# MLP stage start-up: which engine loads and splits the first block of activations, and how the matrix engine waits for them

A Trainium2 kernel in raw Bass, reviewed for correctness before it was run.

## The reference

~~~python
import math
import jax
import jax.numpy as jnp
from jax import lax
import numpy as np
D_MODEL = 1024
BATCH = 1
SEQ = 2048
DEPTH = 1
DEC_BATCH = 1
DEC_SEQ = 32
PAST_LEN = 512
CHUNK = 64
N_META = 16
META_PAD = CHUNK - N_META
DN_HEADS = 8
DN_DK = 64
DN_DV = 64
DN_QK = DN_HEADS * DN_DK
DN_V = DN_HEADS * DN_DV
CONV_W = 4
CONV_CH = 2 * DN_QK + DN_V
SWA_HEADS = 8
SWA_KV = 2
SWA_G = SWA_HEADS // SWA_KV
SWA_HD = 64
WINDOW = 128
WIN_CHUNKS = WINDOW // CHUNK
N_BUCKETS = 32
MAX_DIST = 128
D_FF = 4 * D_MODEL
MIX_WIDTH = DN_V + SWA_HEADS * SWA_HD
OFF_Z = CONV_CH
OFF_A = OFF_Z + DN_V
OFF_B = OFF_A + DN_HEADS
OFF_SQ = OFF_B + DN_HEADS
OFF_SK = OFF_SQ + SWA_HEADS * SWA_HD
OFF_SV = OFF_SK + SWA_KV * SWA_HD
PROJ_WIDTH = OFF_SV + SWA_KV * SWA_HD
DEEP_ALPHA = (2 * DEPTH) ** 0.25
DEEP_BETA = (8 * DEPTH) ** -0.25
LN_EPS = 1e-5
NORM_EPS = 1e-6
kernel_name = 'hybrid_deltanet_swa_streaming_step'
def layer_norm(x, g, b):
    xf = x.astype(jnp.float32)
    mu = jnp.mean(xf, -1, keepdims=True)
    var = jnp.mean(jnp.square(xf - mu), -1, keepdims=True)
    return ((xf - mu) * lax.rsqrt(var + LN_EPS) * g.astype(jnp.float32) + b.astype(jnp.float32)).astype(x.dtype)
def l2_normalize(x):
    return x * lax.rsqrt(jnp.sum(jnp.square(x), -1, keepdims=True) + NORM_EPS)
def t5_bucket(rel):
    half = N_BUCKETS // 2
    max_exact = half // 2
    n = jnp.abs(rel)
    large = max_exact + (jnp.log(jnp.maximum(n, 1).astype(jnp.float32) / max_exact)
                         / math.log(MAX_DIST / max_exact) * (half - max_exact)).astype(jnp.int32)
    large = jnp.minimum(large, half - 1)
    return jnp.where(rel > 0, half, 0) + jnp.where(n < max_exact, n, large)
def rel_bias(table, n_q, n_k, key_offset):
    rel = (jnp.arange(n_k)[None, :] - key_offset) - jnp.arange(n_q)[:, None]
    b = table.astype(jnp.float32)[t5_bucket(rel)]
    return b.reshape(n_q, n_k, SWA_KV, SWA_G).transpose(2, 3, 0, 1)
def short_conv(x, buf, w):
    L = x.shape[1]
    xp = jnp.concatenate([buf.astype(x.dtype), x], axis=1)
    y = sum(xp[:, j:j + L] * w[j] for j in range(CONV_W))
    return jax.nn.silu(y), xp[:, -(CONV_W - 1):]
def gated_delta_rule(q, k, v, g, beta, S0, chunk):
    B, L, H, DK = q.shape
    DV = v.shape[-1]
    n = L // chunk
    def blk(t):
        return jnp.moveaxis(t.reshape((B, n, chunk, H) + t.shape[3:]), 3, 1)
    q, k, v, g, beta = blk(q), blk(k), blk(v), blk(g), blk(beta)
    G = jnp.cumsum(g, axis=-1)
    idx = jnp.arange(chunk)
    causal = idx[:, None] >= idx[None, :]
    strict = idx[:, None] > idx[None, :]
    decay = jnp.exp(jnp.where(causal, G[..., :, None] - G[..., None, :], -jnp.inf))
    kk = jnp.einsum('bhnid,bhnjd->bhnij', k, k)
    A = jnp.where(strict, beta[..., :, None] * kk * decay, 0.0)
    T = A + jnp.eye(chunk, dtype=A.dtype)
    W = lax.linalg.triangular_solve(T, (beta * jnp.exp(G))[..., None] * k,
                                    left_side=True, lower=True, unit_diagonal=True)
    U = lax.linalg.triangular_solve(T, beta[..., None] * v,
                                    left_side=True, lower=True, unit_diagonal=True)
    qk = jnp.einsum('bhnid,bhnjd->bhnij', q, k) * decay
    q_dec = q * jnp.exp(G)[..., None]
    k_dec = k * jnp.exp(G[..., -1:] - G)[..., None]
    g_tot = jnp.exp(G[..., -1])
    def step(S, xs):
        W_c, U_c, qk_c, qd_c, kd_c, gt_c = xs
        u = U_c - jnp.einsum('bhck,bhkv->bhcv', W_c, S)
        o = jnp.einsum('bhck,bhkv->bhcv', qd_c, S) + jnp.einsum('bhij,bhjv->bhiv', qk_c, u)
        S = gt_c[..., None, None] * S + jnp.einsum('bhck,bhcv->bhkv', kd_c, u)
        return S, o
    xs = tuple(jnp.moveaxis(t, 2, 0) for t in (W, U, qk, q_dec, k_dec, g_tot))
    S, o = lax.scan(step, S0, xs)
    o = jnp.moveaxis(jnp.moveaxis(o, 0, 2), 1, 3).reshape(B, L, H, DV)
    return o, S
def deltanet_mixer(proj, conv_buf, S0, w_conv, a_log, dt_bias, norm_w, front_pad, chunk):
    B, L, _ = proj.shape
    f32 = jnp.float32
    qkv, conv_state = short_conv(proj[..., :CONV_CH], conv_buf, w_conv)
    qkv = qkv.astype(f32)
    q = l2_normalize(qkv[..., :DN_QK].reshape(B, L, DN_HEADS, DN_DK)) * DN_DK ** -0.5
    k = l2_normalize(qkv[..., DN_QK:2 * DN_QK].reshape(B, L, DN_HEADS, DN_DK))
    v = qkv[..., 2 * DN_QK:].reshape(B, L, DN_HEADS, DN_DV)
    a = proj[..., OFF_A:OFF_B].astype(f32)
    b = proj[..., OFF_B:OFF_SQ].astype(f32)
    g = -jnp.exp(a_log.astype(f32)) * jax.nn.softplus(a + dt_bias.astype(f32))
    beta = jax.nn.sigmoid(b)
    def pad(t):
        return jnp.pad(t, ((0, 0), (front_pad, 0)) + ((0, 0),) * (t.ndim - 2))
    o, S = gated_delta_rule(pad(q), pad(k), pad(v), pad(g), pad(beta), S0.astype(f32), chunk)
    o = o[:, front_pad:]
    z = proj[..., OFF_Z:OFF_A].astype(f32).reshape(B, L, DN_HEADS, DN_DV)
    o = o * lax.rsqrt(jnp.mean(jnp.square(o), -1, keepdims=True) + NORM_EPS) \
        * norm_w.astype(f32) * jax.nn.silu(z)
    return o.reshape(B, L, DN_V).astype(proj.dtype), conv_state, S.astype(S0.dtype)
def sink_attention(q, k, v, bias, key_valid, sinks):
    s = jnp.einsum('bnqhgd,bnshd->bnhgqs', q, k).astype(jnp.float32) * SWA_HD ** -0.5 + bias
    s = jnp.where(key_valid[None, :, None, None, None, :], s, -jnp.inf)
    sink = jnp.broadcast_to(sinks.astype(jnp.float32).reshape(SWA_KV, SWA_G)[None, None, :, :, None, None],
                            s.shape[:-1] + (1,))
    p = jax.nn.softmax(jnp.concatenate([s, sink], axis=-1), axis=-1)[..., :-1]
    return jnp.einsum('bnhgqs,bnshd->bnqhgd', p.astype(v.dtype), v)
def swa_prompt(proj, bias, key_valid, sinks):
    B, Lr, _ = proj.shape
    L = Lr + META_PAD
    n = L // CHUNK
    span = WIN_CHUNKS * CHUNK
    q = jnp.pad(proj[..., OFF_SQ:OFF_SK], ((0, 0), (META_PAD, 0), (0, 0)))
    q = q.reshape(B, n, CHUNK, SWA_KV, SWA_G, SWA_HD)
    k = proj[..., OFF_SK:OFF_SV].reshape(B, Lr, SWA_KV, SWA_HD)
    v = proj[..., OFF_SV:PROJ_WIDTH].reshape(B, Lr, SWA_KV, SWA_HD)
    pads = ((0, 0), (META_PAD + span, 0), (0, 0), (0, 0))
    kp, vp = jnp.pad(k, pads), jnp.pad(v, pads)
    kb = jnp.concatenate([kp[:, j * CHUNK:j * CHUNK + L].reshape(B, n, CHUNK, SWA_KV, SWA_HD)
                          for j in range(WIN_CHUNKS + 1)], axis=2)
    vb = jnp.concatenate([vp[:, j * CHUNK:j * CHUNK + L].reshape(B, n, CHUNK, SWA_KV, SWA_HD)
                          for j in range(WIN_CHUNKS + 1)], axis=2)
    o = sink_attention(q, kb, vb, bias, key_valid, sinks).reshape(B, L, SWA_HEADS * SWA_HD)
    return o[:, META_PAD:], k[:, -WINDOW:], v[:, -WINDOW:]
def swa_sample(proj, cache_k, cache_v, bias, sinks):
    B, D, _ = proj.shape
    q = proj[..., OFF_SQ:OFF_SK].reshape(B, 1, D, SWA_KV, SWA_G, SWA_HD)
    k = proj[..., OFF_SK:OFF_SV].reshape(B, D, SWA_KV, SWA_HD)
    v = proj[..., OFF_SV:PROJ_WIDTH].reshape(B, D, SWA_KV, SWA_HD)
    kb = jnp.concatenate([cache_k.astype(k.dtype), k], axis=1)[:, None]
    vb = jnp.concatenate([cache_v.astype(v.dtype), v], axis=1)[:, None]
    valid = jnp.ones((1, kb.shape[2]), bool)
    o = sink_attention(q, kb, vb, bias, valid, sinks)
    return o.reshape(B, D, SWA_HEADS * SWA_HD), k, v
def post_sublayers(h, mix, w_o, ln1_g, ln1_b, w_ff1, w_ff2, ln2_g, ln2_b):
    h = layer_norm(DEEP_ALPHA * h + mix @ w_o, ln1_g, ln1_b)
    f = jnp.square(jax.nn.relu(h @ w_ff1)) @ w_ff2
    return layer_norm(DEEP_ALPHA * h + f, ln2_g, ln2_b)
def setup_inputs(seed: int = 0) -> dict:
    key = jax.random.key(seed)
    ks = jax.random.split(key, 24)
    f32 = jnp.float32
    def nrm(k, shape, s):
        return jax.random.normal(k, shape, f32) * s
    cache_len = min(WINDOW, PAST_LEN)
    dt = jnp.exp(jax.random.uniform(ks[10], (DEPTH, DN_HEADS), f32, math.log(1e-3), math.log(1e-1)))
    return {
        'x_prompt': nrm(ks[0], (BATCH, SEQ, D_MODEL), 1.0),
        'x_sample': nrm(ks[1], (DEC_BATCH, DEC_SEQ, D_MODEL), 1.0),
        'state_delta': nrm(ks[2], (DEPTH, DEC_BATCH, DN_HEADS, DN_DK, DN_DV), 0.125),
        'state_conv': nrm(ks[3], (DEPTH, DEC_BATCH, CONV_W - 1, CONV_CH), 1.0),
        'cache_swa_k': nrm(ks[4], (DEPTH, DEC_BATCH, cache_len, SWA_KV, SWA_HD), 1.0),
        'cache_swa_v': nrm(ks[5], (DEPTH, DEC_BATCH, cache_len, SWA_KV, SWA_HD), 1.0),
        'meta_tokens': nrm(ks[6], (N_META, D_MODEL), 1.0),
        'ln_in_g': 1.0 + nrm(ks[7], (D_MODEL,), 0.02),
        'ln_in_b': nrm(ks[8], (D_MODEL,), 0.02),
        'w_in': nrm(ks[9], (DEPTH, D_MODEL, PROJ_WIDTH), D_MODEL ** -0.5),
        'w_conv': nrm(ks[11], (DEPTH, CONV_W, CONV_CH), CONV_W ** -0.5),
        'dn_a_log': jnp.log(jax.random.uniform(ks[12], (DEPTH, DN_HEADS), f32, 1.0, 16.0)),
        'dn_dt_bias': dt + jnp.log(-jnp.expm1(-dt)),
        'dn_norm': 1.0 + nrm(ks[13], (DEPTH, DN_DV), 0.02),
        'swa_sinks': nrm(ks[14], (DEPTH, SWA_HEADS), 0.5),
        'rel_bias_table': nrm(ks[15], (N_BUCKETS, SWA_HEADS), 0.5),
        'w_o': nrm(ks[16], (DEPTH, MIX_WIDTH, D_MODEL), MIX_WIDTH ** -0.5 * DEEP_BETA),
        'ln1_g': 1.0 + nrm(ks[17], (DEPTH, D_MODEL), 0.02),
        'ln1_b': nrm(ks[18], (DEPTH, D_MODEL), 0.02),
        'w_ff1': nrm(ks[19], (DEPTH, D_MODEL, D_FF), D_MODEL ** -0.5),
        'w_ff2': nrm(ks[20], (DEPTH, D_FF, D_MODEL), D_FF ** -0.5 * DEEP_BETA),
        'ln2_g': 1.0 + nrm(ks[21], (DEPTH, D_MODEL), 0.02),
        'ln2_b': nrm(ks[22], (DEPTH, D_MODEL), 0.02),
    }
def reference(x_prompt, x_sample, state_delta, state_conv, cache_swa_k, cache_swa_v,
              meta_tokens, ln_in_g, ln_in_b, w_in, w_conv, dn_a_log, dn_dt_bias, dn_norm,
              swa_sinks, rel_bias_table, w_o, ln1_g, ln1_b, w_ff1, w_ff2, ln2_g, ln2_b):
    B = x_prompt.shape[0]
    D = x_sample.shape[1]
    Wc = cache_swa_k.shape[2]
    span = WIN_CHUNKS * CHUNK
    meta = jnp.broadcast_to(meta_tokens.astype(x_prompt.dtype)[None], (B, N_META, D_MODEL))
    hp = layer_norm(jnp.concatenate([meta, x_prompt], axis=1), ln_in_g, ln_in_b)
    hs = layer_norm(x_sample, ln_in_g, ln_in_b)
    n_blk = (hp.shape[1] + META_PAD) // CHUNK
    key_idx = jnp.arange(n_blk)[:, None] * CHUNK + jnp.arange(span + CHUNK)[None, :] - span
    prompt_key_valid = key_idx >= META_PAD
    bias_prompt = rel_bias(rel_bias_table, CHUNK, span + CHUNK, span)
    bias_sample = rel_bias(rel_bias_table, D, Wc + D, Wc)
    zero_conv = jnp.zeros((B, CONV_W - 1, CONV_CH), state_conv.dtype)
    zero_S = jnp.zeros((B, DN_HEADS, DN_DK, DN_DV), state_delta.dtype)
    p_S, p_conv, p_k, p_v, s_S, s_conv, s_k, s_v = [], [], [], [], [], [], [], []
    for l in range(DEPTH):
        proj = hp @ w_in[l]
        dn_o, conv_new, S_new = deltanet_mixer(proj, zero_conv, zero_S, w_conv[l], dn_a_log[l],
                                               dn_dt_bias[l], dn_norm[l], META_PAD, CHUNK)
        sw_o, k_rows, v_rows = swa_prompt(proj, bias_prompt, prompt_key_valid, swa_sinks[l])
        hp = post_sublayers(hp, jnp.concatenate([dn_o, sw_o], axis=-1), w_o[l],
                            ln1_g[l], ln1_b[l], w_ff1[l], w_ff2[l], ln2_g[l], ln2_b[l])
        p_S.append(S_new); p_conv.append(conv_new); p_k.append(k_rows); p_v.append(v_rows)
        proj = hs @ w_in[l]
        dn_o, conv_new, S_new = deltanet_mixer(proj, state_conv[l], state_delta[l], w_conv[l], dn_a_log[l],
                                               dn_dt_bias[l], dn_norm[l], 0, D)
        sw_o, k_rows, v_rows = swa_sample(proj, cache_swa_k[l], cache_swa_v[l], bias_sample, swa_sinks[l])
        hs = post_sublayers(hs, jnp.concatenate([dn_o, sw_o], axis=-1), w_o[l],
                            ln1_g[l], ln1_b[l], w_ff1[l], w_ff2[l], ln2_g[l], ln2_b[l])
        s_S.append(S_new); s_conv.append(conv_new); s_k.append(k_rows); s_v.append(v_rows)
    y_prompt = hp[:, N_META:]
    y_sample = hs
    return (y_prompt, y_sample, jnp.stack(p_S), jnp.stack(p_conv), jnp.stack(p_k), jnp.stack(p_v),
            jnp.stack(s_S), jnp.stack(s_conv), jnp.stack(s_k), jnp.stack(s_v))
_drawn_inputs = setup_inputs
def setup_inputs(seed=0):
    import zlib
    import numpy as np
    out = dict(_drawn_inputs(seed))
    spreads = {}
    factors = {'meta_tokens': 4.355,
     'dn_norm': 23.134,
     'swa_sinks': 200.0,
     'rel_bias_table': 9.404,
     'ln1_g': 2.746,
     'ln1_b': 2.782,
     'ln2_g': 21.007,
     'ln2_b': 21.484,
     'cache_swa_k': 5.482,
     'cache_swa_v': 4.147}
    for name, (base, spread) in spreads.items():
        noise = np.random.default_rng([zlib.crc32(name.encode()), seed]).standard_normal(out[name].shape)
        drawn = base * np.exp(spread * noise) if base else spread * noise
        out[name] = jnp.asarray(drawn.astype(out[name].dtype))
    for name, factor in factors.items():
        out[name] = (out[name] * factor).astype(out[name].dtype)
    return out
~~~

## The kernel before

This version passed the check below.

Parts that the change does not touch are left out, as marked.

~~~python
from contextlib import ExitStack
import numpy as np
import concourse.bass as bass
import concourse.mybir as mybir
F32 = mybir.dt.float32
F32R = mybir.dt.float32r
ALU = mybir.AluOpType
ACT = mybir.ActivationFunctionType
AX = mybir.AxisListType
P = 128
D_MODEL = 1024
KT = D_MODEL // P
SEQ, N_META, DEC = 2048, 16, 32
TILES = 18
FRAME = TILES * P
FRONT = P - N_META
REAL = N_META + SEQ + DEC
SAMPLE0 = FRONT + N_META + SEQ
HEADS, HD = 8, 64
CONV_W = 4
CONV_UNITS, Z_UNIT, SQ_UNIT, SK_UNIT, SV_UNIT, AB_UNIT = 12, 12, 16, 20, 21, 22
UNITS = 23
FF = 4 * D_MODEL
FT = FF // P
WINDOW = 128
OUT_ROWS = SEQ + DEC
BLOCK = 416
BLOCKS = OUT_ROWS // BLOCK
LN_TILE = BLOCK // 4
N_BUCKETS, MAX_DIST = 32, 128
ALPHA = 2 ** 0.25
LN_EPS, NORM_EPS = 1e-5, 1e-6
MASKED = -1e30
LEVELS = (2, 4, 8, 16, 32)
CHUNK, SPAN = 64, 256
SKEW = 513
HIDING = (0, 1, TILES - 1)
REL = SPAN + P - 1
# ... lines 39 to 61 left out
class Memory:
    def __init__(self, nc, ctx, stage):
        self.nc, self.ctx, self.stage, self.sems = nc, ctx, stage, []
    def sb(self, name, shape, dt=F32):
        return self.ctx.enter_context(self.nc.sbuf_tensor(f"{self.stage}_{name}", shape, dt))
    def ps(self, name, shape=(P, 512)):
        return self.ctx.enter_context(self.nc.psum_tensor(f"{self.stage}_{name}", list(shape), F32))
    def sem(self, name):
        self.sems.append(self.ctx.enter_context(self.nc.semaphore(f"{self.stage}_{name}")))
# ... lines 71 to 83 left out
def project_stage(nc, io):
    with ExitStack() as ctx:
        m = Memory(nc, ctx, "a")
        NB = 420
        NBLK = [(n, min(NB, REAL - n)) for n in range(0, REAL, NB)]
        HIST = CONV_W - 1
        PRE = HIST + N_META + SEQ + HIST + DEC
        SRC_S = HIST + N_META + SEQ
# ... lines 92 to 110 left out
        HB = len(NBLK)
        CHUNK_COLS = 2 * P
        CHUNKS = REAL // CHUNK_COLS
        REST = REAL - CHUNKS * CHUNK_COLS
        with ExitStack() as inner:
# ... lines 116 to 158 left out
            def _(dve):
                dve.memset(eps[:, :], LN_EPS).then_inc(eps_set, 1)
                def statistics(t):
                    p = t.parity
                    dve.wait_ge(x_in[p], t.half * 16 + 16)
                    if t.reaches(2):
                        dve.wait_ge(norm_done, t.n - 1)
# ... lines 166 to 195 left out
            def _(act):
                act.preload_act_table_set("natural_log_exp_and_others")
                act.wait_ge(eps_set, 1)
                def high(t):
                    a, b, cols = columns(t)
                    for g in range(2):
                        act.wait_ge(turned, t.n * 2 + g + 1)
                        src = banks[2 * t.parity + g][:, :].rearrange("p (k c) -> p k c", c=P)[:, :, a:b]
                        act.activation(h_hi[:, 4 * g:4 * g + 4, cols], src, ACT.Copy).then_inc(hi_done, 1)
                def rstd(t):
                    p = t.parity
# ... lines 207 to 210 left out
                def step(t):
# ... lines 212 to 221 left out
                    if not t.loop and t.n == 1:
                        for k in range(2):
                            act.wait_ge(raw_in[k], 16)
                            act.activation(w_hi[:, k, :, :], raw[:, k, :, :], ACT.Copy).then_inc(w_hi_done, 1)
                    if t.parity == 1 and t.reaches(4):
                        evacuate(t.pair - 2)
                def evacuate(j):
                    for p in range(2):
                        act.wait_ge(early_full, j * 2 + p + 1)
                        first = j * CHUNK_COLS + HIST
                        cols = slice(first, first + CHUNK_COLS) if isinstance(j, int) else bass.ds(first, CHUNK_COLS)
                        act.activation(pre[:, p, cols], banks[4 + p][:, 0:CHUNK_COLS], ACT.Copy).then_inc(early_out, 1)
                rstd(Tile(0, 0, False))
                over_tiles(act, step, straight=2)
# ... lines 236 to 238 left out
                for p in range(2):
                    first = HIST + CHUNKS * CHUNK_COLS
                    act.activation(pre[:, p, first:SRC_S], banks[4 + p][:, 0:REST - DEC], ACT.Copy).then_inc(early_out, 1)
                    last = act.activation(pre[:, p, SRC_S + HIST:PRE], banks[4 + p][:, REST - DEC:REST], ACT.Copy)
                last.then_inc(evacuated, 2 * (HB + 1))
                act.wait_ge(raw_in[0], 32)
                act.activation(w_hi[:, 0, :, :], raw[:, 0, :, :], ACT.Copy).then_inc(w_hi_done, 1)
            @block.gpsimd
            def _(pool):
                pool.wait_ge(consts_in, 48)
                def step(t):
                    p = t.parity
                    pool.wait_ge(gain_done, t.n + 1)
                    if t.reaches(2):
                        pool.wait_ge(h_out[p], t.half * 16)
                        pool.wait_ge(turned, t.n * 2 - 2)
                    pool.tensor_tensor(h[:, p, :], normed[:, p, :], shift[:, :], ALU.add).then_inc(h_done, 1)
# ... lines 256 to 320 left out
        GATE_STEPS = 6
# ... lines 322 to 325 left out
        def _(sp):
# ... lines 327 to 334 left out
            def load_conv(u):
                p = u.parity
                at = bass.ds(u.n, 1) if u.loop else slice(u.n, u.n + 1)
                if u.reaches(2):
                    sp.wait_ge(conv_done, u.n - 1)
                    sp.wait_ge(state_out[p], u.half * 32)
                sp.dma_start(taps[:, p, :], io["w_conv"][at].rearrange("o p j -> (o p) j")).then_inc(taps_in[p], 16)
                sp.dma_start(pre[:, p, SRC_S:SRC_S + HIST],
# ... lines 343 to 428 left out
        def _(act):
            def high(u):
                p = u.parity
                act.wait_ge(raw_in[p], u.half * 16 + 16)
                if u.reaches(2):
                    act.wait_ge(product_done, (u.n - 1) * HB)
                act.activation(w_hi[:, p, :, :], raw[:, p, :, :], ACT.Copy).then_inc(w_hi_done, 1)
            def conv_unit(u):
                p = u.parity
                if u.reaches(3):
                    high(u.plus(1))
                if u.reaches(2):
                    act.wait_ge(conv_done, u.n - 1)
                    act.wait_ge(state_out[p], u.half * 32)
                for b in range(HB if u.reaches(2) else 0):
                    act.wait_ge(product_done, u.n * HB + b + 1)
                    for a, e, to in segments(b):
                        at = to - FRONT + HIST + (HIST if to >= SAMPLE0 else 0)
                        act.activation(pre[:, p, at:at + e - a], bank_of(u, b)[:, a:e], ACT.Copy).then_inc(evacuated, 1)
                act.wait_ge(conv_done, u.n + 1)
                if u.reaches(1):
# ... lines 450 to 496 left out
        def _(dve):
# ... lines 498 to 500 left out
            def step(u):
                p = u.parity
                dve.wait_ge(taps_in[p], u.half * 32 + 32)
                dve.wait_ge(evacuated, (u.n + 1) * (HB + 1))
                if u.reaches(1):
# ... lines 506 to 540 left out
def mix_stage(nc, io):
    with ExitStack() as ctx:
# ... lines 543 to 616 left out
        CONST_DMAS = 9
        LOADS = 7
        L = len(LEVELS)
        DELTA, ATTENTION = range(0, 4), range(4, 8)
# ... lines 621 to 623 left out
        def _(sp):
# ... lines 625 to 631 left out
            def load(t):
# ... lines 633 to 645 left out
                for dst, unit, cache in ((keys, SK_UNIT, "cache_k"), (values, SV_UNIT, "cache_v")):
# ... lines 647 to 652 left out
                    sp.dma_start(dst[:, 0:P], before).then_inc(s["tile_in"], 16)
                    sp.dma_start(dst[:, P:SPAN], io["proj"][unit, :, here]).then_inc(s["tile_in"], 16)
                sp.dma_start(gate_rows[:, :], io["gates"][:, here]).then_inc(s["tile_in"], 16)
            def late(t):
# ... lines 657 to 662 left out
            def store(t):
# ... lines 664 to 666 left out
                pass_waits(sp, s["passed"])
                sp.dma_start(io["h1_cols"][:, :, t.span(P)], h1t[:, :, :]).then_inc(s["h1t_out"], 16)
            def store_window(t, k_name, v_name):
                sp.wait_ge(s["tile_in"], by(t, 16 * LOADS))
# ... lines 671 to 722 left out
        def _(pe):
# ... lines 724 to 727 left out
            def front(t):
# ... lines 729 to 788 left out
                scores(t, 1, wide2)
            def scores(t, half, out):
                rows = slice(64 * half, 64 * half + 64)
                for j in range(4):
# ... lines 793 to 952 left out
        def _(dve):
# ... lines 954 to 1064 left out
            def residue(t, g):
                ps, hs = (one1, one2)[g], slice(4 * g, 4 * g + 4)
                dve.wait_ge(s["ks_full"], by(t, 2, g + 1))
                eg = across(e_cum[:, t.parity, hs], HD)
# ... lines 1069 to 1138 left out
            def step(t):
                p, pp = t.plus(-1), t.plus(-2)
                chain, norm = t.reaches(1), t.reaches(2)
                front(t)
                if not chain:
                    level(t, 0, both((split_wo, 0), (split_wo, 1)), both((maxima, t)))
                    level(t, 1, both((split_wo, 2)), both((split_wo, 3)))
# ... lines 1146 to 1150 left out
                level(t, 0, both((residue1, p)), both((maxima, t)))
                level(t, 1, both((update, p)), both((norm_stats, pp)) if norm else nothing)
                level(t, 2, both((new_output, p)), both((sum_squares, p)),
                      both((norm_shift, pp), (norm_gain, pp)) if norm else nothing)
                level(t, 3, both((normalise_o, p)), both((new_state, p), (softmax_sums, t)))
                level(t, 4, both((gate_o, p)), both((scale_attention, t)))
# ... lines 1157 to 1167 left out
        def _(act):
            act.preload_act_table_set("natural_log_exp_and_others")
            act.wait_ge(s["zeroed"], 3)
            def split_wo(pieces):
                for k in pieces:
                    act.wait_ge(s[f"wo_in{k % 2}"], 16 * (k // 2 + 1))
                    act.activation(wo_hi[:, k, :], (x1, h1)[k % 2][:, :], ACT.Copy).then_inc(s["wo_hi_done"], 1)
            def front(t):
                p = t.parity
# ... lines 1177 to 1181 left out
                for g in range(2):
                    hs = slice(4 * g, 4 * g + 4)
                    act.wait_ge(s["ss_full"], by(t, 2, g + 1))
                    act.activation(at[:, hs, :], wide2[:, 512 * g:512 * g + 512].rearrange("p (a c) -> p a c", c=P), ACT.Ln,
# ... lines 1186 to 1198 left out
                act.activation(e_left[:, :], ends[:, 0, :], ACT.Exp).then_inc(s["gate_exps"], 1)
                for half in range(2):
                    rows = slice(64 * half, 64 * half + 64)
                    act.activation(e_end[rows, p, :], ends[rows, 1, 4 * half:4 * half + 4], ACT.Exp).then_inc(s["gate_exps"], 1)
                act.wait_ge(s["qk_scaled"], by(t, 1))
                for g in range(2):
                    copy_inverse(t, g, 0)
                act.wait_ge(s["kv_turned"], by(t, 2))
                for g in range(2):
                    act.activation(v[:, p, 4 * g:4 * g + 4, :], turned_heads(1, g), ACT.Copy).then_inc(s["v_copied"], 1)
            def copy_inverse(t, g, l):
                act.wait_ge(s["m_full"], by(t, 2 * L + 2, 2 * l + g + 1))
                act.activation(mm[:, 4 * g:4 * g + 4, :], heads4(inv[g]), ACT.Copy).then_inc(s["m_done"], 1)
            def probabilities(t, heads):
                act.wait_ge(s["soft_steps"], by(t, 4))
# ... lines 1214 to 1219 left out
            def copy_values(t):
                act.wait_ge(s["vwin_turned"], by(t, 1))
                act.activation(v_rows[:, :, :], one2[:, 0:SPAN].rearrange("p (a c) -> p a c", c=P), ACT.Copy).then_inc(s["vwin_copied"], 1)
            def copy_probs(t):
                for j, ps in ((0, wide1), (1, wide2)):
                    act.wait_ge(s["pt_full"], by(t, 2, j + 1))
                    act.activation(probs_t[:, j, :, :], heads4(ps), ACT.Copy).then_inc(s["pt_copied"], 1)
            def copy_h1(t):
                act.wait_ge(s["h1t_full"], by(t.plus(1), 1))
                act.wait_ge(s["h1t_out"], by(t, 16))
                act.activation(h1t[:, :, :], heads4(wide2), ACT.Copy).then_inc(s["h1t_copied"], 1)
            def square_o(t):
                act.wait_ge(s["o_done"], by(t, 1))
# ... lines 1233 to 1238 left out
            def split_attention(t):
                act.wait_ge(s["attn_mixed"], by(t, 1))
                if t.reaches(1):
                    act.wait_ge(s["wo_full"], by(t.plus(-1), 1))
                act.activation(mix_hi[:, 4:8, :], mixed[:, 4:8, :], ACT.Copy).then_inc(s["mix_hi_done"], 1)
            def split_delta(t):
                act.wait_ge(s["mixd_done"], by(t, 1))
                act.activation(mix_hi[:, 0:4, :], mixed[:, 0:4, :], ACT.Copy).then_inc(s["mix_hi_done"], 1)
            def mix_attention(t):
                act.wait_ge(s["ost_full"], by(t, 1))
                if t.reaches(1):
                    act.wait_ge(s["mix_lo_done"], by(t.plus(-1), 2, 1))
                act.activation(mixed[:, 4:8, :], heads4(one1), ACT.Copy).then_inc(s["attn_mixed"], 1)
            def norm_rstd(t):
                act.wait_ge(s["ln_stats"], by(t, 1))
# ... lines 1254 to 1259 left out
            def step(t):
                p, pp = t.plus(-1), t.plus(-2)
                chain, norm = t.reaches(1), t.reaches(2)
                front(t)
                if chain:
# ... lines 1265 to 1267 left out
                for g in range(2):
                    copy_inverse(t, g, 1)
                if not chain:
                    split_wo(range(2, 4))
                probabilities(t, range(0, 6))
                for g in range(2):
                    copy_inverse(t, g, 2)
                if not chain:
                    split_wo(range(4, 6))
                if norm:
                    norm_rstd(pp)
                probabilities(t, range(6, HEADS))
                if chain:
                    square_o(p)
                for g in range(2):
                    copy_inverse(t, g, 3)
                if not chain:
                    split_wo(range(6, KT))
                if norm:
                    normalise(pp)
                if chain:
# ... lines 1289 to 1295 left out
                for g in range(2):
                    copy_inverse(t, g, 5)
                if norm:
                    copy_h1(pp)
                mix_attention(t)
# ... lines 1301 to 1313 left out
        def _(pool):
# ... lines 1315 to 1321 left out
            def low(t, rows, count):
                at = slice(rows[0], rows[-1] + 1)
                pool.wait_ge(s["mix_hi_done"], by(t, 2, count))
                pool.tensor_tensor(mix_lo[:, at, :], mixed[:, at, :], mix_hi[:, at, :].bitcast(F32), ALU.subtract).then_inc(s["mix_lo_done"], 1)
# ... lines 1326 to 1336 left out
def mlp_stage(nc, io):
    with ExitStack() as ctx:
        m = Memory(nc, ctx, "c")
        UNITS1, UNITS2 = FT, FT
        PER = UNITS1 + UNITS2
        QUARTERS, LN_TILES = 4, 4
        GROUP = UNITS1 // LN_TILES
        TOK = LN_TILE
        BUFFERS = 4
        piece = m.sb("piece", [P, 2, BLOCK])
        h_hi, h_lo = m.sb("h_hi", [P, KT, BLOCK], F32R), m.sb("h_lo", [P, KT, BLOCK], F32R)
        mid_hi, mid_lo = m.sb("mid_hi", [P, FT, BLOCK], F32R), m.sb("mid_lo", [P, FT, BLOCK], F32R)
        positive, square = m.sb("positive", [P, BLOCK]), m.sb("square", [P, 2, BLOCK])
        spare = m.sb("spare", [P, 7])
        raw = m.sb("raw", [P, BUFFERS, KT, P])
        w_hi, w_lo = m.sb("w_hi", [P, 2, KT, P], F32R), m.sb("w_lo", [P, 2, KT, P], F32R)
        out = m.sb("out", [P, KT, BLOCK])
        x, y = m.sb("x", [TOK, 2, D_MODEL]), m.sb("y", [TOK, D_MODEL])
        gain, shift = m.sb("gain", [TOK, D_MODEL]), m.sb("shift", [TOK, D_MODEL])
        ident, eps = m.sb("ident", [P, P]), m.sb("eps", [P, 1])
        stats, mean_var = m.sb("stats", [TOK, LN_TILES, 2, 6]), m.sb("mean_var", [TOK, LN_TILES, 2])
        small = m.sb("small", [TOK, LN_TILES, 3])
        bank1 = [m.ps(f"bank1{p}") for p in range(2)]
        bank2 = [m.ps(f"bank2{p}") for p in range(2)]
        turned = [m.ps(f"turned{p}", (P, D_MODEL)) for p in range(2)]
        first_in = [m.sem(f"first_in{half}") for half in range(2)]
        consts_in, eps_set, passed = m.sem("consts_in"), m.sem("eps_set"), m.sem("passed")
        raw_in = [m.sem(f"raw_in{p}") for p in range(BUFFERS)]
        piece_in = [m.sem(f"piece_in{p}") for p in range(2)]
        w_hi_done, w_lo_done = m.sem("w_hi_done"), m.sem("w_lo_done")
        h_hi_done, h_lo_done = m.sem("h_hi_done"), m.sem("h_lo_done")
        positive_done = m.sem("positive_done")
        product_done, squared = m.sem("product_done"), m.sem("squared")
        mid_hi_done, mid_lo_done = m.sem("mid_hi_done"), m.sem("mid_lo_done")
        res_in = [m.sem(f"res_in{p}") for p in range(2)]
        out_done, out_turned, resid_done = m.sem("out_done"), m.sem("out_turned"), m.sem("resid_done")
        ln_halves, ln_stats, ln_log, ln_rstd = m.sem("ln_halves"), m.sem("ln_stats"), m.sem("ln_log"), m.sem("ln_rstd")
        ln_shift, ln_norm, ln_gain = m.sem("ln_shift"), m.sem("ln_norm"), m.sem("ln_gain")
        y_done, y_out = m.sem("y_done"), m.sem("y_out")
        last_in = [m.sem(f"last_in{i}") for i in range(LN_TILES)]
        last_centred, last_scaled = m.sem("last_centred"), m.sem("last_scaled")
        last_shifted, final_done = m.sem("last_shifted"), m.sem("final_done")
        ctx.callback(m.clear_semaphores)
        block = ctx.enter_context(nc.Block())
        FREE = 4
        counted_ahead = (w_lo_done, product_done, squared, out_done, resid_done, y_done)
        def one(i):
            return slice(i, i + 1) if isinstance(i, int) else bass.ds(i, 1)
        def tokens(first, n):
            return slice(first, first + n) if isinstance(first, int) else bass.ds(first, n)
        def last_rows(i):
            return raw[0:TOK, i, :, :].rearrange("t k n -> t (k n)")
        def over_blocks(engine, step):
            step(0, False, True)
            with engine.Fori(1, BLOCKS - 1) as b:
                step(b, True, True)
            step(BLOCKS - 1, True, False)
        @block.sync
        def _(sp):
            for half in range(2):
                ks = slice(4 * half, 4 * half + 4)
                sp.dma_start(out[:, ks, :], io["h1_cols"][:, ks, P:P + BLOCK]).then_inc(first_in[half], 16)
            def load_constants():
                for dst, src in ((gain, io["ln2_g"].partition_broadcast(TOK)), (shift, io["ln2_b"].partition_broadcast(TOK)),
                                 (ident, io["ident"])):
                    sp.dma_start(dst[:, :], src).then_inc(consts_in, 16)
            def load(u, p, number):
                sp.wait_ge(w_lo_done, FREE + number + 1 - BUFFERS)
                sp.dma_start(raw[:, p, :, :], io["w_ff"][one(u)].rearrange("o p k n -> (o p) k n")).then_inc(raw_in[p], 16)
            def load_piece(b, k, p):
                sp.wait_ge(h_lo_done, b * KT + k - 1)
                sp.dma_start(piece[:, p, :], io["h1_cols"][:, one(k), tokens(P + b * BLOCK, BLOCK)]
                             .rearrange("p o c -> p (o c)")).then_inc(piece_in[p], 16)
            def load_res(b, i, p):
                sp.wait_ge(y_done, FREE + b * LN_TILES + i - 1)
                sp.dma_start(x[:, p, :], io["h1_rows"][tokens(P + b * BLOCK + i * TOK, TOK), :]).then_inc(res_in[p], 16)
            def store(b, i):
                sp.wait_ge(y_done, FREE + b * LN_TILES + i + 1)
                sp.dma_start(io["y"][tokens(b * BLOCK + i * TOK, TOK), :], y[:, :]).then_inc(y_out, 16)
            def step(b, norm, more):
                with sp.Fori(0, LN_TILES // 2) as i2:
                    for p in range(2):
                        i = i2 * 2 + p
                        if norm:
                            load_res(b - 1, i, p)
                        for u in range(GROUP):
                            load(i * GROUP + u, u % BUFFERS, b * PER + i * GROUP + u)
                        if norm:
                            store(b - 1, i)
                if not norm:
                    load_constants()
                with sp.Fori(0, KT // 2) as c2:
                    for c in range(2):
                        if more:
                            load_piece(b + 1, c2 * 2 + c, c)
                        for q in range(QUARTERS):
                            u = c * QUARTERS + q + c2 * 8 + UNITS1
                            load(u, q, b * PER + u)
            over_blocks(sp, step)
            first = (BLOCKS - 1) * BLOCK
            for i in range(LN_TILES):
                sp.wait_ge(w_lo_done, FREE + BLOCKS * PER - BUFFERS + i + 1)
                sp.dma_start(last_rows(i), io["h1_rows"][P + first + i * TOK:P + first + (i + 1) * TOK, :]).then_inc(last_in[i], 16)
            for i in range(LN_TILES):
                if i < LN_TILES - 1:
                    sp.wait_ge(last_shifted, i + 1)
                else:
                    sp.wait_ge(final_done, 1)
                sp.dma_start(io["y"][first + i * TOK:first + (i + 1) * TOK, :], last_rows(i)).then_inc(y_out, 16)
            sp.wait_ge(y_out, 16 * BLOCKS * LN_TILES + 16)
        @block.tensor
        def _(pe):
            def unit(n, place, psum, src_hi, src_lo, start, stop):
                pe.wait_ge(w_lo_done, FREE + n + 1)
                for k in range(KT):
                    last = three_products(pe, psum[:, 0:BLOCK], w_hi[:, place % 2, k, :], w_lo[:, place % 2, k, :],
                                          src_hi[:, k, :], src_lo[:, k, :], start and k == 0, stop and k == KT - 1)
                last.then_inc(product_done, 1)
            def turn(b, i):
                p = i % 2
                pe.wait_ge(out_done, FREE + (b + 1) * KT)
                pe.wait_ge(consts_in, 48)
                pe.wait_ge(resid_done, FREE + b * LN_TILES + i - 1)
                for c in range(KT):
                    last = pe.transpose(turned[p][0:TOK, c * P:c * P + P], out[:, c, i * TOK:i * TOK + TOK], ident[:, :])
                last.then_inc(out_turned, 1)
            def step(b, norm, more):
                pe.wait_ge(h_lo_done, (b + 1) * KT)
                for i in range(LN_TILES):
                    if norm:
                        turn(b - 1, i)
                    with pe.Fori(0, GROUP // BUFFERS) as j:
                        for p in range(BUFFERS):
                            done = b * UNITS1 + i * GROUP + j * BUFFERS + p
                            pe.wait_ge(squared, FREE + done - 1)
                            unit(b * PER + i * GROUP + j * BUFFERS + p, p, bank1[p % 2], h_hi, h_lo, True, True)
                with pe.Fori(0, KT // 2) as c2:
                    for c in range(2):
                        pe.wait_ge(out_done, FREE + b * KT + c2 * 2 + c - 1)
                        for q in range(QUARTERS):
                            pe.wait_ge(mid_lo_done, b * UNITS1 + (q + 1) * KT)
                            unit(b * PER + UNITS1 + c2 * 8 + c * QUARTERS + q, q, bank2[c],
                                 mid_hi[:, q * KT:q * KT + KT, :], mid_lo[:, q * KT:q * KT + KT, :],
                                 q == 0, q == QUARTERS - 1)
            over_blocks(pe, step)
            for i in range(LN_TILES):
                turn(BLOCKS - 1, i)
        @block.gpsimd
        def _(pool):
            with pool.Fori(0, BLOCKS * PER // BUFFERS) as i:
                for p in range(BUFFERS):
                    pool.wait_ge(w_hi_done, i * BUFFERS + p + 1)
                    pool.tensor_tensor(w_lo[:, p % 2, :, :], raw[:, p, :, :], w_hi[:, p % 2, :, :].bitcast(F32),
                                       ALU.subtract).then_inc(w_lo_done, 1)
            for i in range(LN_TILES - 1):
                pool.wait_ge(last_scaled, i + 1)
                pool.tensor_tensor(last_rows(i), last_rows(i), shift[:, :], ALU.add).then_inc(last_shifted, 1)
        @block.scalar
        def _(act):
            act.preload_act_table_set("natural_log_exp_and_others")
            act.wait_ge(eps_set, 1)
            def high(n, fill, p):
                act.wait_ge(raw_in[p], fill * 16 + 16)
                act.wait_ge(product_done, FREE + n - 1)
                act.activation(w_hi[:, p % 2, :, :], raw[:, p, :, :], ACT.Copy).then_inc(w_hi_done, 1)
            def rstd(b, i, p):
                n = b * LN_TILES + i + 1
                act.wait_ge(ln_stats, n)
                act.activation(small[:, p, 0:1], mean_var[:, p, 1:2], ACT.Ln, bias=eps[0:TOK, :]).then_inc(ln_log, 1)
                act.wait_ge(ln_log, n)
                act.activation(small[:, p, 1:2], small[:, p, 0:1], ACT.Exp, scale=-0.5).then_inc(ln_rstd, 1)
            def normalise(b, i, p):
                act.wait_ge(ln_shift, b * LN_TILES + i + 1)
                act.activation(x[:, p, :], x[:, p, :], ACT.Identity, bias=small[:, p, 2:3], scale=small[:, p, 1:2]).then_inc(ln_norm, 1)
            def step(b, norm, more):
                with act.Fori(0, LN_TILES // 2) as i2:
                    for p in range(2):
                        i = i2 * 2 + p
                        for u in range(GROUP):
                            high(b * PER + i * GROUP + u, b * (PER // BUFFERS) + i * (GROUP // BUFFERS) + u // BUFFERS,
                                 u % BUFFERS)
                            if norm and u == 3:
                                rstd(b - 1, i, p)
                                normalise(b - 1, i, p)
                with act.Fori(0, UNITS2 // BUFFERS) as j:
                    for u in range(BUFFERS):
                        high(b * PER + UNITS1 + j * BUFFERS + u, (b * PER + UNITS1) // BUFFERS + j
                             if isinstance(b, int) else b * (PER // BUFFERS) + UNITS1 // BUFFERS + j, u)
            for k in range(KT):
                act.wait_ge(first_in[k // 4], 16)
                act.activation(h_hi[:, k, :], out[:, k, :], ACT.Copy).then_inc(h_hi_done, 1)
            over_blocks(act, step)
            for i in range(LN_TILES):
                rstd(BLOCKS - 1, i, i)
                if i < LN_TILES - 1:
                    act.wait_ge(ln_rstd, (BLOCKS - 1) * LN_TILES + i + 1)
                    act.wait_ge(last_centred, i + 1)
                    act.activation(last_rows(i), last_rows(i), ACT.Identity, scale=small[:, i, 1:2]).then_inc(last_scaled, 1)
        @block.vector
        def _(dve):
            dve.memset(eps[:, :], LN_EPS).then_inc(eps_set, 1)
            for p, ahead in enumerate(counted_ahead):
                dve.memset(spare[:, p:p + 1], 0.0).then_inc(ahead, FREE)
            dve.memset(spare[:, 6:7], 0.0).then_inc(y_out, 16)
            def split_piece(b, k, half, p):
                n = b * KT + k + 1
                dve.wait_ge(piece_in[p], half * 16 + 16)
                dve.tensor_copy(h_hi[:, one(k), :], piece[:, p:p + 1, :]).then_inc(h_hi_done, 1)
                dve.wait_ge(h_hi_done, n)
                dve.tensor_tensor(h_lo[:, one(k), :], piece[:, p:p + 1, :], h_hi[:, one(k), :].bitcast(F32),
                                  ALU.subtract).then_inc(h_lo_done, 1)
            def split_mid(b, f, u):
                p, n = u % 2, b * UNITS1 + f + 1
                dve.wait_ge(product_done, FREE + b * PER + f + 1)
                src = bank1[p][:, 0:BLOCK]
                dve.tensor_scalar(positive[:, :], src, 0.0, None, ALU.max).then_inc(positive_done, 1)
                dve.wait_ge(positive_done, n)
                dve.scalar_tensor_tensor(square[:, p, :], src, 0.0, positive[:, :], ALU.max, ALU.mult).then_inc(squared, 1)
# ... lines 1555 to 1572 left out
            def norm_scale(b, i, p):
                n = b * LN_TILES + i + 1
                dve.wait_ge(ln_norm, n)
                dve.wait_ge(consts_in, 48)
                dve.tensor_tensor(x[:, p, :], x[:, p, :], gain[:, :], ALU.mult).then_inc(ln_gain, 1)
                dve.wait_ge(ln_gain, n)
                dve.wait_ge(y_out, n * 16)
                dve.tensor_tensor(y[:, :], x[:, p, :], shift[:, :], ALU.add).then_inc(y_done, 1)
            def step(b, norm, more):
                with dve.Fori(0, LN_TILES // 2) as i2:
                    for i in range(2):
                        for u in range(GROUP):
                            split_mid(b, i2 * 2 * GROUP + i * GROUP + u, u)
                            if norm and u == 0:
                                dve.wait_ge(res_in[i], ((b - 1) * 2 + i2 + 1) * 16)
                                statistics(b - 1, i2 * 2 + i, i, x[:, i, :], i)
                            if norm and u == 1:
                                norm_shift(b - 1, i2 * 2 + i, i)
                            if norm and u == 2:
                                norm_scale(b - 1, i2 * 2 + i, i)
                with dve.Fori(0, KT // 2) as c2:
                    for c in range(2):
                        if more:
                            dve.wait_ge(product_done, FREE + b * PER + UNITS1)
                            split_piece(b + 1, c2 * 2 + c, b * (KT // 2) + c2, c)
                        dve.wait_ge(product_done, FREE + b * PER + UNITS1 + c2 * 8 + (c + 1) * QUARTERS)
                        dve.tensor_copy(out[:, one(c2 * 2 + c), :], bank2[c][:, 0:BLOCK].unsqueeze(1)).then_inc(out_done, 1)
            for k in range(KT):
                dve.wait_ge(h_hi_done, k + 1)
                dve.tensor_tensor(h_lo[:, k, :], out[:, k, :], h_hi[:, k, :].bitcast(F32), ALU.subtract).then_inc(h_lo_done, 1)
            over_blocks(dve, step)
            for i in range(LN_TILES):
                rows = last_rows(i)
                dve.wait_ge(last_in[i], 16)
                statistics(BLOCKS - 1, i, i % 2, rows, i)
                dve.wait_ge(ln_stats, (BLOCKS - 1) * LN_TILES + i + 1)
                dve.scalar_tensor_tensor(rows, rows, mean_var[:, i, 0:1], gain[:, :], ALU.subtract, ALU.mult).then_inc(last_centred, 1)
            dve.wait_ge(ln_rstd, BLOCKS * LN_TILES)
            dve.wait_ge(last_centred, LN_TILES)
            dve.scalar_tensor_tensor(rows, rows, small[:, i, 1:2], shift[:, :], ALU.mult, ALU.add).then_inc(final_done, 1)
def layout(inputs):
    a = {k: np.asarray(v) for k, v in inputs.items()}
    f = np.float32
    out = {}
    out["x"] = np.concatenate([np.zeros((FRONT, D_MODEL), f), a["meta_tokens"], a["x_prompt"][0], a["x_sample"][0],
                               np.zeros((FRAME - SAMPLE0 - DEC, D_MODEL), f)])
    w = a["w_in"][0]
    off_a, off_b, off_sq = 2048, 2056, 2064
    off_sk, off_sv = 2576, 2704
    cols = [w[:, 0:2048]]
    for t in range(4):
        cols += [w[:, off_sq + 64 * t:off_sq + 64 * t + 64], w[:, off_sq + 256 + 64 * t:off_sq + 320 + 64 * t]]
    cols += [w[:, off_sk:off_sv], w[:, off_sv:off_sv + 128]]
    even_odd = [0, 2, 4, 6, 1, 3, 5, 7]
    cols += [w[:, off_a:off_b][:, even_odd], np.zeros((D_MODEL, 24), f), w[:, off_b:off_sq][:, even_odd],
             np.zeros((D_MODEL, 88), f)]
# ... lines 1629 to 1645 left out
    rel = np.arange(REL) - (SPAN - 1)
    half, exact = N_BUCKETS // 2, N_BUCKETS // 4
    n = np.abs(rel)
    large = exact + (np.log(np.maximum(n, 1).astype(f) / exact) / f(np.log(MAX_DIST / exact)) * f(half - exact)).astype(np.int32)
    bucket = np.where(rel > 0, half, 0) + np.where(n < exact, n, np.minimum(large, half - 1))
    out["one_hot"] = (np.arange(N_BUCKETS)[:, None] == bucket[None, :]).astype(f)
    out["table"] = a["rel_bias_table"]
# ... lines 1653 to 1655 left out
    out["norm_w"] = np.tile(a["dn_norm"][0], 2).reshape(P, 1)
# ... lines 1657 to 1665 left out
SCRATCH = {"skew": (HEADS, P, SKEW), "h1_rows": (FRAME, D_MODEL), "h1_cols": (P, KT, FRAME),
           "h_rows": (FRAME, D_MODEL), "proj": (AB_UNIT, P, FRAME), "gates": (2 * HEADS, FRAME)}
OUTPUTS = {"y": (OUT_ROWS, D_MODEL), "state_prompt": (P, 4, HD), "state_sample": (P, 4, HD), "k_prompt": (P, P), "v_prompt": (P, P),
# ... lines 1669 to 1674 left out
def kernel(**inputs):
# ... lines 1676 to 1679 left out
    io = {name: nc.dram_tensor(f"in_{name}", array.shape, F32, kind="ExternalInput").ap()
          for name, array in arrays.items()}
    for name, shape in SCRATCH.items():
        io[name] = nc.dram_tensor(f"scratch_{name}", shape, F32, kind="Internal").ap()
    for name, shape in OUTPUTS.items():
        io[name] = nc.dram_tensor(f"out_{name}", shape, F32, kind="ExternalOutput").ap()
# ... lines 1686 to 1700 left out
~~~

## The change

The change shortens the start of the MLP stage. The two loads of the first block of `h1_cols` move from the sync queue to the scalar queue, so the sync queue can begin with weights at once. The vector engine now makes both `h_hi` and `h_lo` for that block, which frees the scalar engine to split the first weights. The tensor engine no longer waits for all eight slices before its first product but waits slice by slice inside the first unit.

~~~diff
--- before.py
+++ after.py
@@ -1392,11 +1392,8 @@
                 step(b, True, True)
             step(BLOCKS - 1, True, False)
         @block.sync
         def _(sp):
-            for half in range(2):
-                ks = slice(4 * half, 4 * half + 4)
-                sp.dma_start(out[:, ks, :], io["h1_cols"][:, ks, P:P + BLOCK]).then_inc(first_in[half], 16)
             def load_constants():
                 for dst, src in ((gain, io["ln2_g"].partition_broadcast(TOK)), (shift, io["ln2_b"].partition_broadcast(TOK)),
                                  (ident, io["ident"])):
                     sp.dma_start(dst[:, :], src).then_inc(consts_in, 16)
@@ -1445,11 +1442,13 @@
                 sp.dma_start(io["y"][first + i * TOK:first + (i + 1) * TOK, :], last_rows(i)).then_inc(y_out, 16)
             sp.wait_ge(y_out, 16 * BLOCKS * LN_TILES + 16)
         @block.tensor
         def _(pe):
-            def unit(n, place, psum, src_hi, src_lo, start, stop):
+            def unit(n, place, psum, src_hi, src_lo, start, stop, arriving=False):
                 pe.wait_ge(w_lo_done, FREE + n + 1)
                 for k in range(KT):
+                    if arriving:
+                        pe.wait_ge(h_lo_done, k + 1)
                     last = three_products(pe, psum[:, 0:BLOCK], w_hi[:, place % 2, k, :], w_lo[:, place % 2, k, :],
                                           src_hi[:, k, :], src_lo[:, k, :], start and k == 0, stop and k == KT - 1)
                 last.then_inc(product_done, 1)
             def turn(b, i):
@@ -1460,17 +1459,19 @@
                 for c in range(KT):
                     last = pe.transpose(turned[p][0:TOK, c * P:c * P + P], out[:, c, i * TOK:i * TOK + TOK], ident[:, :])
                 last.then_inc(out_turned, 1)
             def step(b, norm, more):
-                pe.wait_ge(h_lo_done, (b + 1) * KT)
+                if norm:
+                    pe.wait_ge(h_lo_done, (b + 1) * KT)
                 for i in range(LN_TILES):
                     if norm:
                         turn(b - 1, i)
                     with pe.Fori(0, GROUP // BUFFERS) as j:
                         for p in range(BUFFERS):
                             done = b * UNITS1 + i * GROUP + j * BUFFERS + p
                             pe.wait_ge(squared, FREE + done - 1)
-                            unit(b * PER + i * GROUP + j * BUFFERS + p, p, bank1[p % 2], h_hi, h_lo, True, True)
+                            unit(b * PER + i * GROUP + j * BUFFERS + p, p, bank1[p % 2], h_hi, h_lo, True, True,
+                                 arriving=not norm and i == 0 and p == 0)
                 with pe.Fori(0, KT // 2) as c2:
                     for c in range(2):
                         pe.wait_ge(out_done, FREE + b * KT + c2 * 2 + c - 1)
                         for q in range(QUARTERS):
@@ -1492,8 +1493,11 @@
                 pool.wait_ge(last_scaled, i + 1)
                 pool.tensor_tensor(last_rows(i), last_rows(i), shift[:, :], ALU.add).then_inc(last_shifted, 1)
         @block.scalar
         def _(act):
+            for half in range(2):
+                ks = slice(4 * half, 4 * half + 4)
+                act.dma_start(out[:, ks, :], io["h1_cols"][:, ks, P:P + BLOCK]).then_inc(first_in[half], 16)
             act.preload_act_table_set("natural_log_exp_and_others")
             act.wait_ge(eps_set, 1)
             def high(n, fill, p):
                 act.wait_ge(raw_in[p], fill * 16 + 16)
@@ -1521,11 +1525,8 @@
                 with act.Fori(0, UNITS2 // BUFFERS) as j:
                     for u in range(BUFFERS):
                         high(b * PER + UNITS1 + j * BUFFERS + u, (b * PER + UNITS1) // BUFFERS + j
                              if isinstance(b, int) else b * (PER // BUFFERS) + UNITS1 // BUFFERS + j, u)
-            for k in range(KT):
-                act.wait_ge(first_in[k // 4], 16)
-                act.activation(h_hi[:, k, :], out[:, k, :], ACT.Copy).then_inc(h_hi_done, 1)
             over_blocks(act, step)
             for i in range(LN_TILES):
                 rstd(BLOCKS - 1, i, i)
                 if i < LN_TILES - 1:
@@ -1597,8 +1598,10 @@
                             split_piece(b + 1, c2 * 2 + c, b * (KT // 2) + c2, c)
                         dve.wait_ge(product_done, FREE + b * PER + UNITS1 + c2 * 8 + (c + 1) * QUARTERS)
                         dve.tensor_copy(out[:, one(c2 * 2 + c), :], bank2[c][:, 0:BLOCK].unsqueeze(1)).then_inc(out_done, 1)
             for k in range(KT):
+                dve.wait_ge(first_in[k // 4], 16)
+                dve.tensor_copy(h_hi[:, k, :], out[:, k, :]).then_inc(h_hi_done, 1)
                 dve.wait_ge(h_hi_done, k + 1)
                 dve.tensor_tensor(h_lo[:, k, :], out[:, k, :], h_hi[:, k, :].bitcast(F32), ALU.subtract).then_inc(h_lo_done, 1)
             over_blocks(dve, step)
             for i in range(LN_TILES):
~~~

## The check

The check is the build for the chip, then a run in the instruction-level simulator with its race detector on. The run must end, and the outputs must be finite and agree with the reference within bounds. The ways it can end:

A. it passes
B. a data race: two accesses to the same memory (SBUF, PSUM or DRAM) that nothing orders, a PSUM bank conflict among them
C. a semaphore race: a wait that different increments can meet, or an increment or clear that is not ordered with a wait and can change what the wait sees
D. deadlock or hang: instructions wait on each other for ever, whether the build finds the cycle, the simulator stops, or the run times out
E. NaN or inf turns up in an output or on the way
F. wrong values: finite, but they differ from the reference by more than the check allows
G. a read of memory that was never written or still holds another tile's data, or an access out of bounds
H. the build refuses the kernel: no space, an operand or instruction that the hardware rules do not allow, or a check of the builder such as low-precision accumulation
I. the chip stops the program with an error

## The review, before the run

**`out` at start-up.** The scalar queue writes it with `act.dma_start(out[:, ks, :], ...)`, adding 16 to `first_in[half]`. The only readers are now on the vector engine, behind `dve.wait_ge(first_in[k // 4], 16)`. Slices 0–3 map to half 0 and slices 4–7 to half 1, which matches `ks`. Each semaphore gets one increment of 16, so no second DMA can fill the count.

**`out` reused for results.** The first later write is `dve.tensor_copy(out[:, one(c2 * 2 + c), :], bank2...)`, behind a wait on `product_done`. The first unit cannot finish before `h_lo_done` reaches 8. All start-up reads of `out` are therefore complete by then.

**`h_hi` and `h_lo`.** The vector engine writes `h_hi[:, k, :]`, waits `h_hi_done >= k + 1`, then subtracts and increments `h_lo_done`. The same-engine read after write is covered by a semaphore. A tensor wait of `h_lo_done >= k + 1` covers both tensors for slice k, because the subtraction followed the copy's completion. The wait stands before `three_products`, so all three products of that slice are behind it. Slices are disjoint bytes, so the vector engine may write slice k+1 while slice k is read.

**Waits over the loop.** `arriving=not norm and i == 0 and p == 0` holds in step 0 only. `GROUP // BUFFERS` is 2, so the eight waits run on j = 0 and again on j = 1, where they already hold. Units with p = 1 to 3 and i > 0 follow in order on the same engine. Steps 1 to 4 have `norm` true and keep `pe.wait_ge(h_lo_done, (b + 1) * KT)`.

**Counts.** `h_hi_done` and `h_lo_done` each still receive 8 at start-up. `split_piece(1, 0, ...)` expects n = 9 and gets it. `load_piece(1, 0)` waits for 7 and `load_piece(1, 1)` for 8, unchanged. `h_hi_done` is now incremented by one engine alone, which is simpler than before.

**Second fill of `h_hi`.** `split_piece` waits `product_done >= FREE + b * PER + UNITS1`, so every first-layer product has finished reading.

**Deadlock.** The scalar DMAs wait on nothing. The vector engine does its memsets before the start-up loop, so `eps_set` and the counts of 4 are available. The sync engine's first load needs `w_lo_done >= 1`. The first two `high` calls need `product_done` of 3 and 4, both covered. The tensor engine then needs `w_lo_done >= 5` and `h_lo_done >= 1`, and neither depends on a product. There is no cycle.

**PSUM.** A wait inside an accumulation group changes no flags: `start and k == 0` and `stop and k == KT - 1` are untouched. The vector engine touches no bank during the start-up loop.

**Dtype and rules.** `split_piece` already uses `tensor_copy` from F32 into F32R. Both operands are [128, 416]. A difference in rounding from the scalar copy is absorbed, since `h_lo` is computed from the stored `h_hi`. The scalar queue is a hardware-descriptor queue, and the Trainium skill's DMA page allows plain copies from it.

**Least trusted place.** The first action of the scalar engine is now a DMA that reads `h1_cols`, written by the previous stage, overwrites SBUF the previous stage may have used, and increments `first_in`. It depends on the stage boundary and on `clear_semaphores`, whose body is not shown. The earlier version already had the vector engine run `dve.memset(eps[:, :], LN_EPS).then_inc(eps_set, 1)` and the sync engine issue the same load with no wait. The boundary must therefore already order those two engines after the clear and the old buffers. A boundary that left out only the scalar engine is unlikely.

Chances: A 91%, B 3%, C 2%, D 1%, E 0.5%, F 0.5%, G 0.5%, H 1%, I 0.5%.

Forecast: A

## The result

The version passed the check.

## Which parts matter

Each of these was run through the same check:

- the change without its part at lines 1396 to 1398 (from `for half in range(2):`) of the kernel before: failed with a data race ("RaceCondition: Single-core race (core 0) / WRITE(c_out) without proper synchronization with prior op WRITE(c_out) that updates c_first_in0 to 16, but this WRITE only waited on c_first_in0 >= 0. Both are SDMA packets (numbered per (queue, engine) ring, over the whole run, in the order their producers registered them): prior is packets on HWDGE queue of SP (qSPDynamicHW) engines 0,1,2,3,4,5,6,7,8,9,10,11,12,13,14,15 (#363 on engine 0); current is packets on HWDGE queue of Activation (qActDynamicHW) engines 0,1,2,3,4,5,6,7,8,9,10,11,12,13,14,15 (#0 on engin")
- the change without its part at lines 1449 to 1452 (from `def unit(n, place, psum, src_hi, src_lo, start, stop):`) of the kernel before: was refused by the build ("AssertionError: assertion failed: bass.cur_block.is_none() /   line 1687, in kernel: build(nc, io) /   line 1675, in build: mlp_stage(nc, io)")
- the change without its part at lines 1525 to 1601 (from `for k in range(KT):`) of the kernel before: passed the check

## Why

**The loads of `out` have one owner.** Only the scalar queue now issues `act.dma_start(out[:, ks, :], ...)`, and each `first_in[half]` receives 16 once. The vector engine waits `first_in[k // 4] >= 16` before it reads slice k. Slices 0–3 belong to half 0 and slices 4–7 to half 1, as `ks` divides them.

The slip here is to move the loads without deleting the old ones. With the sync-queue loads kept, the check failed with a data race: `WRITE(c_out) without proper synchronization with prior op WRITE(c_out) that updates c_first_in0 to 16`. The two writers are packets of the SP queue and of the Activation queue. By the code, each `first_in` would then also receive 32, so a wait for 16 would no longer name one load.

**Tensor reads of `h_hi` and `h_lo`.** Block 0 loses the wait for all eight slices, since `pe.wait_ge(h_lo_done, (b + 1) * KT)` now runs only under `norm`. The first unit replaces it with `pe.wait_ge(h_lo_done, k + 1)` before each slice's `three_products`. One semaphore covers both tensors, because the vector engine waits `h_hi_done >= k + 1` before the subtraction that increments `h_lo_done`.

Only the first unit needs these waits. When it ends, the count has reached 8, and later units run on the same engine. `GROUP // BUFFERS` is 2, so the waits stand in both trips of `j`; in the second they already hold, because nothing lowers the count during the stage. `BLOCKS` is 5, and steps 1 to 4 keep the whole-block wait.

Leaving out the new `unit` was refused by the build at `bass.cur_block.is_none()`. The likely cause is that the call still passes `arriving=` to a function without that parameter; the message does not say so. That run therefore does not show what missing waits would do. Keeping the parameter but dropping the wait would leave the first two units of block 0 reading `h_hi` and `h_lo` unordered with their writes; from the third unit on, the wait on `squared` needs a `split_mid` that follows the start-up split (not run).

**The split on the vector engine.** `tensor_copy` increments `h_hi_done`, and the same engine waits on it before subtracting. Without that wait, `h_lo` could be made from an `h_hi` not yet written (not run). `h_lo` is computed from the stored `h_hi`, so what the copy rounds off goes into `h_lo`, up to the rounding of `h_lo` itself.

Leaving out this part, so that the scalar engine copies and the vector engine only subtracts, also passed. The move between engines is therefore not needed for correctness; each `h_hi_done` increment keeps its place in the order either way.

**Reuse of `out` and `h_hi`.** Results first overwrite `out` after `product_done >= FREE + b * PER + UNITS1 + c2 * 8 + (c + 1) * QUARTERS`, which is 4 + 32 + 4 = 40 for block 0. That implies the first unit finished, hence `h_lo_done >= 8` and every start-up read of `out` is done. `split_piece` refills `h_hi` only after 36, when all 32 first-layer products are done.

**No cycle.** The scalar loads wait on nothing. The vector engine performs the memsets that pre-count the semaphores of `counted_ahead`, then the start-up split, before any wait on a product. Placing the split after `over_blocks(dve, step)` would deadlock: `split_mid` would wait for a product that waits for `h_lo_done` (not run).

**What the evidence does not settle.** The stage boundary that frees `out` is not printed. The pass shows that it orders the scalar queue well enough for the detector. No run gives a time, so the gain at start-up is unproved.

## On a chip

No run shown was on a chip, so the speed gain is open. The Trainium skill's SBUF page says a vector copy in a 2-port mode locks GpSimd out of the shared port for the whole instruction; if the new fp32 `tensor_copy` takes that mode, it may delay the first `w_lo` subtractions, which affects time and not values. How the vector engine rounds into F32R on silicon is not shown, though the code forms `h_lo` from whatever was stored.

## The review in hindsight

The forecast was right. The deciding step was to show that one tensor-engine wait covers two tensors: the subtraction that raises `h_lo_done` follows the completed copy into `h_hi`. The second was the count of where `arriving` is true, which closed the gap left by the wait now under `norm`.

The line "Each semaphore gets one increment of 16, so no second DMA can fill the count" was also well aimed: with the old loads kept, the check reported two unordered writes of `c_out`, the earlier of which updates `c_first_in0`.

The least trusted place, the stage boundary, was closed by analogy with the vector memset and the sync load rather than by a line of code. That was fair, since the boundary is among the lines left out, and the pass agrees with it. No real flaw shows in the other steps.

## What to carry to other kernels

When a load moves to another queue, check that the old one is gone: here two queues loading the same buffer was a data race, although both raised the same semaphore. When one whole-buffer wait is split into waits per slice, find the first reader of each slice on every path, and check that the semaphore waited on comes after every tensor that reader uses. When a copy moves to another engine, check that its semaphore is still raised once per slice, that each reader still waits for it, and that nothing relied on the old engine's program order; here the kernel passed with the copy on either engine.
